# A change to a kernel

A Trainium2 kernel in raw Bass. Each change is traced through the code before it is run; then its result is given, and at the end why.

## The inputs

From the reference program:

~~~python
D_MODEL = 2048
BATCH = 1
SEQ = 256
DEPTH = 1
DA_HEADS = 4
DA_HD = 64
DA_W = DA_HEADS * 2 * DA_HD
SW_HEADS = 8
SW_KV = 2
SW_HD = 64
WINDOW = 128
SW_QW = SW_HEADS * SW_HD
SW_KW = SW_KV * SW_HD
MB_HEADS = 8
MB_HD = 64
MB_W = MB_HEADS * MB_HD
MB_BLOCK = 256
MB_TOPK = 3
MB_CHUNK = 32
Q_BLOCK = 128
N_BUCKETS = 32
MAX_DIST = 128
N_ATT_HEADS = DA_HEADS + SW_HEADS + MB_HEADS
N_BRANCH = 3
IN_W = 3 * DA_W + SW_QW + 2 * SW_KW + 3 * MB_W + N_BRANCH * D_MODEL
D_FF = 5632
CONV_W = 3
EPS = 1e-6
DEPTH_2 = 2
SB_HEADS = 8
SB_HEAD_DIM = 128
SB_WIDTH = SB_HEADS * SB_HEAD_DIM
POOL_WINDOWS = (2, 4, 8, 16)
POOL_GROUPS = len(POOL_WINDOWS)
POOL_WIDTH = D_MODEL - SB_WIDTH
POOL_GROUP_DIM = POOL_WIDTH // POOL_GROUPS
MIX_WIDTH = SB_WIDTH + POOL_WIDTH
EVEN_IN = 4 * SB_WIDTH + 2 * POOL_WIDTH
BLOCK_Q = 128
RWKV_HEAD_DIM = 64
RWKV_HEADS = D_MODEL // RWKV_HEAD_DIM
DECAY_LORA = 96
ICLR_LORA = 96
GN_EPS = 64e-5
L2_EPS = 1e-12
LN_EPS = 1e-5
N_EVEN = (DEPTH_2 + 1) // 2
def setup_inputs(seed=0):
    out = dict(first_inputs(seed))
    for name, value in second_inputs(seed + 1).items():
        if name != "x":
            out[name + "_2"] = value
    return out
def setup_inputs(seed=0):
    import zlib
    import numpy as np
    out = dict(_drawn_inputs(seed))
    spreads = {}
    factors = {'diff_subln_g': 3.129,
     'sinks': 5.254,
     'post_mix_g': 2.949,
     'pre_ffn_g': 3.091,
     'post_ffn_g': 4.315,
     'conv_b': 2.994,
     'od_w1_2': 8.0,
     'od_w2_2': 8.0,
     'od_a0_2': 7.562,
     'od_k_k_2': 23.03,
     'od_k_a_2': 4.981,
     'od_gn_w_2': 6.75,
     'od_gn_b_2': 25.304}
    for name, (base, spread) in spreads.items():
        noise = np.random.default_rng([zlib.crc32(name.encode()), seed]).standard_normal(out[name].shape)
        drawn = base * np.exp(spread * noise) if base else spread * noise
        out[name] = __import__('jax').numpy.asarray(drawn.astype(out[name].dtype))
    for name, factor in factors.items():
        out[name] = (out[name] * factor).astype(out[name].dtype)
    return out
~~~

## The kernel

This version passes the check below. Parts that the changes do not touch are left out, as marked.

~~~python
import math
from contextlib import ExitStack
import numpy as np
import concourse.bass as bass
from concourse import mybir
F32 = mybir.dt.float32
F32R = mybir.dt.float32r
ALU = mybir.AluOpType
ACT = mybir.ActivationFunctionType
AX = mybir.AxisListType
D = 2048
KT = D // 128
S = 256
D_FF = 5632
FT_TILES = D_FF // 128
PANEL = 512
EPS = 1e-6
LN_EPS = 1e-5
GN_EPS = 64e-5
NEG = -1e30
N_BUCKETS = 32
MAX_DIST = 128
N_HEADS_1 = 20
ALPHA = 4 ** 0.25
POOL_WINDOWS = (2, 4, 8, 16)
LORA = 96
# ... lines 27 to 70 left out
TABLE_WIDTHS = {}
def table_layout():
    at, out = 0, {}
    for name, a in constant_tables().items():
        out[name] = (at, a.shape[1])
        at += a.shape[1]
    return out, at
class Job:
    def __init__(self, name, weights, panels, chunks, stationary, looped):
        self.name, self.panels, self.chunks = name, panels, chunks
        self.weights = weights
        self.stationary = stationary
        self.looped = looped
        self.g0 = self.p0 = 0
    def place(self, g0, p0):
        self.g0, self.p0 = g0, p0
        return g0 + self.panels * self.chunks, p0 + self.panels
def build(nc, a, segments="ABCD"):
    ctx = ExitStack()
    tables, table_cols = table_layout()
    KB = 1024
    BASE = 16512
    PH = 87
    def at(name, shape, dt, kb):
        return nc.alloc_sbuf_tensor_at(name, shape, dt, offset=BASE + int(kb * KB))
    semaphores = {}
    def sem(name):
        if name not in semaphores:
            semaphores[name] = ctx.enter_context(nc.semaphore(name))
        return semaphores[name]
    def dram(name, shape):
        return nc.dram_tensor(name, shape, F32, kind="Internal").ap()
    def table(name):
        c, w = tables[name]
        return a["tables"][:, c:c + w]
# ... lines 106 to 108 left out
    X = at("X", [128, 2, D], F32, 64)
# ... lines 110 to 117 left out
    PS = [ctx.enter_context(nc.psum_tensor(f"bank{i}", [128, 512], F32)) for i in range(8)]
    jobs = []
    plan = {}
    def add_job(name, weights, panels, chunks, stationary, looped):
        j = Job(name, weights, panels, chunks, stationary, looped)
        g, p = (jobs[-1].g0 + jobs[-1].panels * jobs[-1].chunks,
                jobs[-1].p0 + jobs[-1].panels) if jobs else (0, 0)
        j.place(g, p)
        jobs.append(j)
        plan[name] = j
    def kview(w):
        return w.rearrange("(k p) n -> p k n", p=128)
    def chunk_of(g):
        for j in jobs:
            if g < j.g0 + j.panels * j.chunks:
                return j, (g - j.g0) // j.chunks, (g - j.g0) % j.chunks
        return None, 0, 0
    def width_of(g):
        j, p, _ = chunk_of(g)
        return 0 if j is None else j.weights(p)[3]
    def load_weights(sp):
        for j in jobs:
            def one(p, g, c, wait=True, slot=0):
                w, k0, col, width = j.weights(p)
                if wait:
                    sp.wait_ge(sem("w_low_made"), g - 3)
                sp.dma_start(raw[slot][:, :, 0:width],
                             w[:, k0 + 4 * c:k0 + 4 * c + 4, bass.ds(col, width)]
                             ).then_inc(sem(f"raw_loaded{slot}"), 16)
            if not j.looped:
                for p in range(j.panels):
                    for c in range(j.chunks):
# ... lines 150 to 168 left out
    def split_high(act, g, slot, width, first_uses):
        act.wait_ge(sem(f"raw_loaded{slot}"), first_uses)
        act.wait_ge(sem("w_used"), g - 1) if not (isinstance(g, int) and g < 2) else None
        act.activation(wh[slot % 2][:, :, 0:width], raw[slot][:, :, 0:width], ACT.Copy
                       ).then_inc(sem("w_high_made"), 1)
    def split_low(vec, g, slot, width):
        vec.wait_ge(sem("w_high_made"), g + 1)
        vec.tensor_tensor(wl[slot % 2][:, :, 0:width], raw[slot][:, :, 0:width],
                          wh[slot % 2][:, :, 0:width].bitcast(F32), ALU.subtract
                          ).then_inc(sem("w_low_made"), 1)
    def splits(eng, high, j, g_rel, count, i=None):
        for n in range(g_rel + 2, g_rel + 2 + count):
            g_static = j.g0 + n
            slot = g_static % 4
            if i is None:
                w = width_of(g_static)
                if not w:
                    continue
                if high:
                    split_high(eng, g_static, slot, w, 16 * (g_static // 4 + 1))
                else:
                    split_low(eng, g_static, slot, w)
            else:
                per = j.looped * j.chunks
                last = j.g0 + (j.panels // j.looped - 1) * per + n
                w = PANEL
                if not width_of(last):
                    raise ValueError("a looped job cannot end the stream")
                if high:
                    split_high(eng, i * per + g_static, slot, w, i * (4 * per) + 16 * (g_static // 4 + 1))
                else:
                    split_low(eng, i * per + g_static, slot, w)
    def splits_begin(eng, high):
        for g in range(2):
            slot = g % 4
            if high:
                split_high(eng, g, slot, width_of(g), 16)
            else:
                split_low(eng, g, slot, width_of(g))
    def panel_products(pe, j, p_static, g, P, ready=None):
        width = j.weights(p_static)[3]
        par = (j.p0 + (p_static if isinstance(p_static, int) else p_static[1])) % 2
        acc = [PS[2 * par + t] for t in range(2)]
        pe.wait_ge(sem("acc_free"), P + 1)
        for c in range(j.chunks):
            slot = (j.g0 + (p_static if isinstance(p_static, int) else p_static[1]) * j.chunks + c) % 4 % 2
            hi, lo, k0 = j.stationary(p_static, c)
            pe.wait_ge(sem("w_low_made"), g + (c + 1))
            for k in range(4):
                if ready is not None:
                    ready(c, k)
                for t in range(2):
# ... lines 221 to 227 left out
            mm.then_inc(sem("w_used"), 1)
    def evacuate(act, j, p_static, g_end, out, free=None):
        width = j.weights(p_static)[3]
        par = (j.p0 + (p_static if isinstance(p_static, int) else p_static[1])) % 2
        if free is not None:
            free()
        act.wait_ge(sem("w_used"), g_end)
        act.activation(out(0), PS[2 * par][:, 0:width], ACT.Copy)
        act.activation(out(1), PS[2 * par + 1][:, 0:width], ACT.Copy).then_inc(sem("acc_free"), 1)
    def run_pe(pe, j, ready_first=None, between=None):
        if not j.looped:
            for p in range(j.panels):
                r = ready_first if p == 0 else None
# ... lines 241 to 243 left out
            return
        if ready_first is not None:
            ready_first(None, None)
        with pe.Fori(0, j.panels // j.looped) as i:
            for q in range(j.looped):
                panel_products(pe, j, (i, q), i * (j.looped * j.chunks) + (j.g0 + q * j.chunks),
                               i * j.looped + (j.p0 + q))
    def run_act(act, j, out, free=None, post=None, each=None):
        if not j.looped:
            for p in range(j.panels):
                for c in range(p * j.chunks, (p + 1) * j.chunks):
                    splits(act, True, j, c, 1)
                    if each:
                        each(c)
                evacuate(act, j, p, j.g0 + (p + 1) * j.chunks, lambda t: out(p, t),
                         None if free is None else lambda: free(p))
                if post:
                    post(p)
            return
        per = j.looped * j.chunks
        with act.Fori(0, j.panels // j.looped) as i:
            for q in range(j.looped):
                splits(act, True, j, q * j.chunks, j.chunks, i)
                evacuate(act, j, (i, q), i * per + (j.g0 + (q + 1) * j.chunks),
                         lambda t: out((i, q), t), None if free is None else lambda: free((i, q)))
                if post:
                    post((i, q))
    def run_vec(vec, j, post=None, each=None):
        if not j.looped:
            for p in range(j.panels):
                for c in range(p * j.chunks, (p + 1) * j.chunks):
                    splits(vec, False, j, c, 1)
                    if each:
                        each(c)
# ... lines 278 to 280 left out
        with vec.Fori(0, j.panels // j.looped) as i:
            for q in range(j.looped):
                splits(vec, False, j, q * j.chunks, j.chunks, i)
                if post:
                    post((i, q))
    def panel_number(j, p):
        return j.p0 + p if isinstance(p, int) else p[0] * j.looped + (j.p0 + p[1])
    def panel_index(j, p):
        return p if isinstance(p, int) else p[0] * j.looped + p[1]
    class Turn:
        count = high = 0
        def __init__(self, tiles, split):
            self.tiles, self.split = tiles, split
            self.first, self.first_high = Turn.count, Turn.high
            Turn.count += tiles // 2
            Turn.high += tiles // 2 if split else 0
    Turn.count = Turn.high = 0
    def turn_pe(pe, turn, src, ready):
        for n in range(turn.tiles // 2):
            m = turn.first + n
            ready(n)
            if m >= 4:
                pe.wait_ge(sem("turned_read"), m - 3)
            for k in range(2):
                for t in range(2):
                    tr = pe.transpose(PS[4 + m % 4][:, 256 * k + 128 * t:256 * k + 128 * t + 128],
                                      src(2 * n + k, t), ident[:, :])
            tr.then_inc(sem("turned"), 1)
    def turn_high(act, turn, out, scale=None):
        for n in range(turn.tiles // 2):
            m = turn.first + n
            act.wait_ge(sem("turned"), m + 1)
            bank = PS[4 + m % 4]
            if scale is None or scale(2 * n) is None:
                act.activation(out[:, 2 * n:2 * n + 2, :], bank[:, :], ACT.Copy
                               ).then_inc(sem("x_high_made"), 1)
            else:
                act.activation(out[:, 2 * n, :], bank[:, 0:256], ACT.Copy, scale=scale(2 * n))
                act.activation(out[:, 2 * n + 1, :], bank[:, 256:512], ACT.Copy,
                               scale=scale(2 * n + 1)).then_inc(sem("x_high_made"), 1)
    def turn_low(vec, turn, hi, lo, scale=None):
        for n in range(turn.tiles // 2):
            m = turn.first + n
            vec.wait_ge(sem("x_high_made"), turn.first_high + n + 1)
            bank = PS[4 + m % 4]
            if scale is None or scale(2 * n) is None:
                vec.tensor_tensor(lo[:, 2 * n:2 * n + 2, :],
                                  bank[:, :].rearrange("p (k s) -> p k s", k=2),
# ... lines 329 to 337 left out
    def turned_ready(pe, turn):
        def ready(c, k):
            if c is None:
                pe.wait_ge(sem("turned_read"), turn.first + turn.tiles // 2)
            elif k % 2 == 0:
                pe.wait_ge(sem("turned_read"), turn.first + 2 * c + k // 2 + 1)
        return ready
    class Root:
        count = 0
        def __init__(self, col, width, n, eps):
            self.at = slice(col, col + width)
            self.n, self.eps = n, eps
            self.first = Root.count
            Root.count += 1
    Root.count = 0
    def root_vec_1(vec, r):
        vec.tensor_scalar(stat[:, r.at], stat[:, r.at], 1.0 / r.n, r.eps, ALU.mult, ALU.add
                          ).then_inc(sem("mean_made"), 1)
    def root_act(act, r):
        act.wait_ge(sem("mean_made"), r.first + 1)
        act.activation(stat[:, r.at], stat[:, r.at], ACT.Sqrt).then_inc(sem("root_made"), 1)
    def root_vec_2(vec, r):
        vec.wait_ge(sem("root_made"), r.first + 1)
        vec.reciprocal(stat[:, r.at], stat[:, r.at]).then_inc(sem("inverse_made"), 1)
        vec.wait_ge(sem("inverse_made"), r.first + 1)
    def square_sums(act, src, cols, junk, ready):
        ready()
        for t in range(2):
            op = act.activation(junk[:, t, :] if junk.shape[1] == 2 else junk[:, 0, :], src(t), ACT.Square,
                                accum_out=stat[:, cols + t:cols + t + 1])
            if t == 0 and junk.shape[1] == 1:
                op.then_inc(sem("square_half"), 1)
                SQ.act += 1
                act.wait_ge(sem("square_half"), SQ.act)
        op.then_inc(sem("squares_made"), 1)
    class SQ:
        act = 0
    XR = a["x"].rearrange("o (t p) d -> p (o t) d", p=128)
# ... lines 376 to 388 left out
    def start_pe(pe):
        pe.wait_ge(sem("start_loaded"), 16 * 8)
        pe.transpose(PS[4][:, 0:128], vec_in[:, :], ident[:, :])
        for i in range(4):
            tr = pe.transpose(PS[5][:, 88 * i:88 * i + 88], conv_in[:, i, :], ident[0:88, 0:88])
        tr.then_inc(sem("gains_turned"), 1)
        pe.wait_ge(sem("gains_ready"), 1)
    def start_vec(vec):
        vec.memset(small[:, :], 0.0).then_inc(sem("acc_free"), 2)
        vec.wait_ge(sem("gains_turned"), 1)
        vec.tensor_copy(gains[:, :], PS[4][:, 0:128])
        vec.tensor_copy(conv[:, :, :], PS[5][:, 0:352].rearrange("p (i k) -> p i k", i=4)
                        ).then_inc(sem("gains_ready"), 1)
    xh = at("a_h_high", [128, KT, S], F32R, PH)
    xl = at("a_h_low", [128, KT, S], F32R, PH + 16)
    PJ = at("a_proj", [128, 2, 3840], F32, PH + 56)
    FT = at("a_feature_rows", [128, 22, S], F32, PH + 32)
    KS = at("a_k_swapped", [128, 2, 128], F32, PH + 54)
    FB = [at(f"a_bias{i}", [128, 384], F32, PH + 86 + 1.5 * i) for i in range(4)]
    PR = [at(f"a_probs{i}", [128, 384], F32, PH + 92 + 1.5 * i) for i in range(2)]
    PT = [at(f"a_probs_turned{i}", [128, 384], F32, PH + 95 + 1.5 * i) for i in range(2)]
    TM = at("a_first_map", [128, 2, 128], F32, PH + 98)
# ... lines 411 to 417 left out
    XN = at("a_normed", [128, 2, D], F32, PH + 56)
    JK = at("a_squares", [128, 1, D], F32, PH + 104)
    yh = at("a_y_high", [128, 12, S], F32R, PH + 32)
    yl = at("a_y_low", [128, 12, S], F32R, PH + 44)
    GA = at("a_gates", [128, 2, 3 * D], F32, PH + 56)
    BR = [at(f"a_branch{i}", [128, 2, PANEL], F32, PH + 104 + 4 * i) for i in range(2)]
    BG = [at(f"a_gate_bias{i}", [128, PANEL], F32, PH + 112 + 2 * i) for i in range(2)]
    MX = at("a_mix", [128, 2, D], F32, PH)
    mh = at("a_mix_high", [128, KT, S], F32R, PH + 16)
    ml = at("a_mix_low", [128, KT, S], F32R, PH + 32)
    YA = at("a_out", [128, 2, D], F32, PH + 56)
    RA = at("a_out_gain", [128, D], F32, PH + 112)
    bias_rows = dram("bias_rows", [20, 384])
    QKV, GATES = 3840, 3840
    V_COL = {"a": 1024, "b": 2176, "c": 3328}
    if "A" in segments:
        w_in_v = kview(a["w_in"][0])
        add_job("qkv", lambda p: (w_in_v, 0, PANEL * p, PANEL if p < 7 else 256), 8, 4,
                lambda p, c: (xh, xl, 4 * c), 0)
        add_job("gates", lambda p: (w_in_v, 0, ((p if isinstance(p, int) else p[0] * 2 + p[1]) * PANEL) + GATES, PANEL),
                12, 4, lambda p, c: (xh, xl, 4 * c), 2)
        w_branch = [kview(a[n][0]) for n in ("w_oa", "w_ob", "w_oc")]
# ... lines 440 to 446 left out
    def units():
        out = [("a", h, h, m, 4 + h, V_COL["a"] + 128 * h, 128, 128 * h) for h in range(4) for m in range(2)]
        for h in range(8):
            kv = h // 4
            out.append(("b", 4 + h, 8 + h // 2, h % 2, 12 if kv == h % 2 else 13,
                        V_COL["b"] + 64 * kv, 64, 512 + 64 * h))
        out += [("c", 12 + h, 14 + h // 2, h % 2, 18 + h // 2, V_COL["c"] + 64 * h, 64, 1536 + 64 * h)
                for h in range(8)]
        return out
    U = units()
# ... lines 457 to 485 left out
    def ft_source(k, t):
        if k == 13:
            return KS[:, t, :]
        col = 128 * k if k < 8 else 1536 + 128 * (k - 8) if k < 12 else 2048 if k == 12 else 2304 + 128 * (k - 14)
        return PJ[:, t, col:col + 128]
# ... lines 491 to 497 left out
        def ft_ready(n):
            pe.wait_ge(sem("acc_free"), jq.p0 + jq.panels + 2)
            if n == 6:
                pe.wait_ge(sem("k_swapped"), 1)
# ... lines 502 to 537 left out
        def y_ready(n):
            pe.wait_ge(sem("y_made"), len(U))
            pe.wait_ge(sem("y_normed"), 1)
# ... lines 541 to 547 left out
    def a_act(act):
# ... lines 549 to 587 left out
        def gate(p):
            n, b = p // 3, p % 3
            col = b * D + n * PANEL
            act.wait_ge(sem("gate_biased"), 12)
            act.activation(GA[:, :, col:col + PANEL], GA[:, :, col:col + PANEL], ACT.Sigmoid)
            if p >= 2:
                act.wait_ge(sem("mix_made"), p - 1)
        run_act(act, jb, lambda p, t: BR[p % 2][:, t, :], free=gate)
        turn_high(act, TA_m, mh)
        run_act(act, plan["mix_out"], lambda p, t: YA[:, t, PANEL * p:PANEL * p + PANEL])
# ... lines 598 to 600 left out
    MAXES = []
# ... lines 602 to 605 left out
    def a_vec(vec):
# ... lines 607 to 686 left out
        def bias(p):
            P = panel_number(jg, p)
            vec.wait_ge(sem("acc_free"), P + 3)
            i, q = p
            vec.wait_ge(sem(f"gate_bias_loaded{q}"), i * 16 + 16)
            g = GA[:, :, bass.ds((i * 2 + q) * PANEL, PANEL)]
            vec.tensor_tensor(g, g, BG[q][:, :].unsqueeze(1).to_broadcast([128, 2, PANEL]), ALU.add
                              ).then_inc(sem("gate_biased"), 1)
        run_vec(vec, jg, bias)
        jb = plan["branches"]
        def mix(p):
            n, b = p // 3, p % 3
            vec.wait_ge(sem("acc_free"), jb.p0 + p + 3)
            g = GA[:, :, b * D + n * PANEL:b * D + n * PANEL + PANEL]
            m = MX[:, :, n * PANEL:n * PANEL + PANEL]
            if b == 0:
                vec.tensor_tensor(m, BR[p % 2][:, :, :], g, ALU.mult).then_inc(sem("mix_made"), 1)
            else:
                vec.tensor_tensor(BR[p % 2][:, :, :], BR[p % 2][:, :, :], g, ALU.mult).then_inc(sem("branch_gated"), 1)
                vec.wait_ge(sem("branch_gated"), 2 * n + b)
                vec.wait_ge(sem("mix_made"), p)
                vec.tensor_tensor(m, m, BR[p % 2][:, :, :], ALU.add).then_inc(sem("mix_made"), 1)
# ... lines 709 to 716 left out
    def add_normed(vec, y, col, row, done):
        for t in range(2):
            vec.scalar_tensor_tensor(out=y[:, t, :], in0=y[:, t, :], scalar=stat[:, col + t:col + t + 1],
                                     in1=row[:, :], op0=ALU.mult, op1=ALU.mult).then_inc(sem(done), 1)
        for t in range(2):
            vec.wait_ge(sem(done), t + 1)
            vec.tensor_tensor(X[:, t, :], X[:, t, :], y[:, t, :], ALU.add).then_inc(sem(done), 1)
    OUTR = a["out"].rearrange("o (t p) d -> p (o t) d", p=128)
# ... lines 725 to 728 left out
    BN = at("b_normed", [128, 2, D], F32, PH + 48)
    JB = at("b_squares", [128, 1, D], F32, PH + 104)
    fh = at("b_ff_high", [128, FT_TILES, S], F32R, PH + 32)
    fl = at("b_ff_low", [128, FT_TILES, S], F32R, PH + 76)
    UP = [at(f"b_up{q}", [128, 2, PANEL], F32, 64 + 4 * q) for q in range(2)]
    CV = [at(f"b_conv{q}", [128, 4, S], F32, 72 + 4 * q) for q in range(2)]
    CW = at("b_taps", [128, 2, 4, 4], F32, 86.5)
    YB = at("b_out", [128, 2, D], F32, PH)
    RB = at("b_out_gain", [128, D], F32, PH + 16)
    x_kept = dram("x_kept", [S, D])
    XKEPT = x_kept.rearrange("(t p) d -> p t d", p=128)
    if "B" in segments:
        w_up_v, w_down_v = kview(a["w_up"][0]), kview(a["w_down"][0])
        add_job("up", lambda p: (w_up_v, 0, p[0] * PANEL + D_FF * p[1] if not isinstance(p, int) else 0, PANEL),
                22, 4, lambda p, c: (bh, bl, 4 * c), 2)
        add_job("down", lambda p: (w_down_v, 0, PANEL * p, PANEL), 4, 11, lambda p, c: (fh, fl, 4 * c), 0)
        TB_h = Turn(16, True)
        RT_b, RT_f = Root(12, 2, D, EPS), Root(14, 2, D, EPS)
    ROUNDS = 11
    def b_pool(gp):
        gp.wait_ge(sem("mix_added"), 4) if "A" in segments else gp.wait_ge(sem("x_loaded"), 16)
        gp.dma_start(XKEPT, X[:, :, :]).then_inc(sem("x_kept"), 16)
        gp.wait_ge(sem("ff_low_made"), ROUNDS)
        gp.wait_ge(sem("x_kept"), 16)
        gp.dma_start(X[:, :, :], XKEPT).then_inc(sem("x_back"), 16)
        gp.dma_start(RB[:, :], a["post_ffn_g"][0].partition_broadcast(128)).then_inc(sem("ffn_gain_loaded"), 16)
    def b_pe(pe):
        turn_pe(pe, TB_h, lambda k, t: BN[:, t, 128 * k:128 * k + 128], lambda n: pe.wait_ge(sem("b_normed"), 1))
        j = plan["up"]
        turned_ready(pe, TB_h)(None, None)
        def turn_up(i, q, first=False):
            pe.wait_ge(sem("acc_free"), i * 2 + (j.p0 + q + 3))
            for b in range(2):
                if not first:
                    pe.wait_ge(sem("convolved"), i * 4 + (2 * q + b - 3))
                bank = PS[4 + 2 * q + b]
                for k in range(2):
                    for t in range(2):
                        f = 2 * b + k
                        tr = pe.transpose(bank[:, 256 * k + 128 * t:256 * k + 128 * t + 128],
                                          UP[q][:, t, 128 * f:128 * f + 128], ident[:, :])
                tr.then_inc(sem("up_turned"), 1)
        def products(i, q):
            panel_products(pe, j, (i, q), i * 8 + (j.g0 + q * 4), i * 2 + (j.p0 + q))
        products(0, 0)
        products(0, 1)
        turn_up(0, 0, True)
        products(1, 0)
        turn_up(0, 1, True)
        products(1, 1)
        turn_up(1, 0)
        with pe.Fori(2, ROUNDS) as i:
            products(i, 0)
            turn_up(i - 1, 1)
            products(i, 1)
            turn_up(i, 0)
        turn_up(ROUNDS - 1, 1)
        run_pe(pe, plan["down"], lambda c, k: pe.wait_ge(sem("ff_low_made"), c + 1) if k == 0 else None)
    def b_act(act):
        square_sums(act, lambda t: X[:, t, :], 12, JB,
                    lambda: act.wait_ge(sem("mix_added"), 4) if "A" in segments else act.wait_ge(sem("x_loaded"), 16))
        root_act(act, RT_b)
        turn_high(act, TB_h, bh, lambda k: gains[:, 16 + k:17 + k])
        j = plan["up"]
        act.wait_ge(sem("x_kept"), 16)
        def some_splits(i, q, first, count):
            at = q * 4 + first
            splits(act, True, j, at, count, i) if not isinstance(i, int) else splits(act, True, j, i * 8 + at, count)
        def panel(i, q, free, first=0):
            some_splits(i, q, first, 4 - first)
            if free:
                act.wait_ge(sem("up_turned"), i * 4 + (2 * q - 2))
            evacuate(act, j, (i, q), i * 8 + (j.g0 + 4 * q + 4), lambda t: UP[q][:, t, :])
        def last_tap(i, q):
            act.wait_ge(sem("taps_ready"), i * 2 + (q + 1))
            for b in range(2):
                act.wait_ge(sem("up_turned"), i * 4 + (2 * q + b + 1))
                for k in range(2):
                    f = 2 * b + k
                    op = act.activation(CV[q][:, f, :], PS[4 + 2 * q + b][:, 256 * k:256 * k + 256], ACT.Identity,
                                        scale=CW[:, q, 2, f:f + 1], bias=CW[:, q, 3, f:f + 1])
                op.then_inc(sem("last_tap"), 1)
        def gelu(i):
            act.wait_ge(sem("convolved"), i * 4 + 2)
            act.activation(CV[0][:, :, :], CV[0][:, :, :], ACT.Gelu_apprx_tanh).then_inc(sem("gelu_made"), 1)
        def high(i):
            act.wait_ge(sem("ff_made"), i + 1)
            act.activation(fh[:, bass.ds(i * 4, 4), :], CV[1][:, :, :], ACT.Copy).then_inc(sem("ff_high_made"), 1)
        def gate_tap(i, free):
            if free:
                act.wait_ge(sem("ff_made"), i)
            last_tap(i, 0)
        def value_tap(i, free):
            if free:
                act.wait_ge(sem("ff_low_made"), i)
            last_tap(i, 1)
        panel(0, 0, False)
        panel(0, 1, False)
        gate_tap(0, False)
        panel(1, 0, True)
        value_tap(0, False)
        gelu(0)
        panel(1, 1, True)
        high(0)
        gate_tap(1, True)
        with act.Fori(2, ROUNDS) as i:
            panel(i, 0, True)
            value_tap(i - 1, True)
            some_splits(i, 1, 0, 1)
            gelu(i - 1)
            panel(i, 1, True, 1)
            high(i - 1)
            gate_tap(i, True)
        value_tap(ROUNDS - 1, True)
        gelu(ROUNDS - 1)
        high(ROUNDS - 1)
        jd = plan["down"]
        run_act(act, jd, lambda p, t: YB[:, t, PANEL * p:PANEL * p + PANEL])
        square_sums(act, lambda t: YB[:, t, :], 14, JB2, lambda: act.wait_ge(sem("acc_free"), jd.p0 + 4 + 2))
        root_act(act, RT_f)
    JB2 = at("b_squares_out", [128, 1, D], F32, PH + 24)
    def b_vec(vec):
        vec.wait_ge(sem("squares_made"), SQB)
        root_vec_1(vec, RT_b)
        root_vec_2(vec, RT_b)
        for t in range(2):
            op = vec.tensor_scalar(BN[:, t, :], X[:, t, :], stat[:, 12 + t:13 + t], None, ALU.mult)
        op.then_inc(sem("b_normed"), 1)
        turn_low(vec, TB_h, bh, bl, lambda k: gains[:, 16 + k:17 + k])
        j = plan["up"]
        def panel(i, q, first=0, count=4):
            at = q * 4 + first
            splits(vec, False, j, at, count, i) if not isinstance(i, int) else splits(vec, False, j, i * 8 + at, count)
        def taps(i, q, free):
            if free:
                vec.wait_ge(sem("last_tap"), i * 4 + (2 * q - 2))
            src = conv[:, :, bass.ds(i * 4 + 44 * q, 4)]
            vec.tensor_copy(CW[:, q, :, :], src).then_inc(sem("taps_ready"), 1)
            vec.wait_ge(sem("taps_ready"), i * 2 + (q + 1))
        def older_taps(i, q, between=None):
            for b in range(2):
                if b and between:
                    between()
                vec.wait_ge(sem("last_tap"), i * 4 + (2 * q + b + 1))
                for k in range(2):
                    f = 2 * b + k
                    for lag in (1, 2):
                        src = PS[4 + 2 * q + b][:, 256 * k:256 * k + 256 - lag]
                        c = CV[q][:, f, lag:256]
                        op = vec.scalar_tensor_tensor(out=c, in0=src, scalar=CW[:, q, 2 - lag, f:f + 1], in1=c,
                                                      op0=ALU.mult, op1=ALU.add)
                        if lag == 1:
                            op.then_inc(sem("tap_added"), 1)
                            vec.wait_ge(sem("tap_added"), i * 8 + (4 * q + f + 1))
                op.then_inc(sem("convolved"), 1)
        def product(i):
            vec.wait_ge(sem("gelu_made"), i + 1)
            vec.wait_ge(sem("convolved"), i * 4 + 4)
            vec.tensor_tensor(CV[1][:, :, :], CV[1][:, :, :], CV[0][:, :, :], ALU.mult).then_inc(sem("ff_made"), 1)
        def low(i):
            vec.wait_ge(sem("ff_high_made"), i + 1)
            vec.tensor_tensor(fl[:, bass.ds(i * 4, 4), :], CV[1][:, :, :], fh[:, bass.ds(i * 4, 4), :].bitcast(F32),
                              ALU.subtract).then_inc(sem("ff_low_made"), 1)
        def gate(i, free, between=None):
            taps(i, 0, free)
            older_taps(i, 0, between)
        def value(i, free, between=None):
            taps(i, 1, free)
            older_taps(i, 1, between)
            product(i)
        panel(0, 0)
        panel(0, 1)
        gate(0, False)
        panel(1, 0)
        value(0, False)
        panel(1, 1)
        low(0)
        gate(1, True)
        with vec.Fori(2, ROUNDS) as i:
            panel(i, 0)
            taps(i - 1, 1, True)
            older_taps(i - 1, 1)
            panel(i, 1, 0, 1)
            product(i - 1)
            panel(i, 1, 1, 3)
            low(i - 1)
            gate(i, True)
# ... lines 916 to 924 left out
    SQB = 4 if "A" in segments else 1
    ch = at("c_x_high", [128, KT, S], F32R, PH)
    cl = at("c_x_low", [128, KT, S], F32R, PH + 16)
    PC = at("c_proj", [128, 2, 6144], F32, PH + 32)
    FC = at("c_feature_rows", [128, 16, S], F32, PH + 80)
    SP = [at(f"c_softplus{i}", [128, 384], F32, PH + 96 + 1.5 * i) for i in range(2)]
    TC = [at(f"c_log{i}", [128, 384], F32, PH + 99 + 1.5 * i) for i in range(2)]
    WT = [at(f"c_weights{i}", [128, 384], F32, PH + 102 + 1.5 * i) for i in range(2)]
# ... lines 933 to 936 left out
    before = at("c_before", [128, 128], F32, PH + 116)
    hidden = at("c_hidden", [128, 128], F32, PH + 116.5)
    PL = at("c_pooled", [128, 8, S], F32, PH + 80)
    WP = at("c_pool_weights", [128, 2, 4, 256], F32, PH + 88)
    YC = at("c_out", [128, 2, D], F32, PH + 80)
    LN = at("c_norm_rows", [128, 2, D], F32, PH + 96)
    if "C" in segments:
        w_ev = kview(a["ev_w_in_2"][0])
        add_job("even_in", lambda p: (w_ev, 0, (p if isinstance(p, int) else p[0] * 2 + p[1]) * PANEL, PANEL),
                12, 4, lambda p, c: (ch, cl, 4 * c), 2)
        w_eo = kview(a["ev_w_out_2"][0])
        add_job("even_out", lambda p: (w_eo, 0, PANEL * p, PANEL), 4, 4, lambda p, c: (ch, cl, 4 * c), 0)
        TC_x, TC_f, TC_m = Turn(16, True), Turn(16, False), Turn(16, True)
    def diagonal(x):
        return x[:, :].rearrange("p (b s) -> p b s", b=3)[:, 0:3:2, :]
    def c_ready(e):
        if "B" in segments:
            e.wait_ge(sem("ffn_added"), 4)
        else:
            e.wait_ge(sem("x_loaded"), 16)
# ... lines 957 to 964 left out
        gp.dma_start(before[:, :], table("before")).then_inc(sem("c_loaded"), 16)
# ... lines 966 to 1101 left out
    NORMS = {}
    def norm_act(act, n):
        n = n if "C" in segments else 0
        act.wait_ge(sem("variance_ready"), n + 1)
        act.activation(nstat[:, 94:96], nstat[:, 94:96], ACT.Sqrt).then_inc(sem("deviation_made"), 1)
    def norm_vec(vec, y, rows, loaded, job, done, n):
        n = n if "C" in segments else 0
        steps = [9 * n]
        def step(op):
            steps[0] += 1
            op.then_inc(sem("norm_step"), 1)
        def behind(k=0):
            vec.wait_ge(sem("norm_step"), steps[0] - k)
# ... lines 1115 to 1137 left out
        for i, f in enumerate((ALU.mult, ALU.add)):
            for t in range(2):
                behind(1 if i == 0 or t == 0 else 0)
                op = vec.tensor_tensor(X[:, t, :], X[:, t, :], rows[:, i, :], f)
                if i == 0:
# ... lines 1143 to 1149 left out
    MT = at("d_mixed", [128, KT, S], F32, PH + 32)
    dh = [at(f"d_high{i}", [128, KT, S], F32R, PH + 48 + 32 * i) for i in range(2)]
    dl = [at(f"d_low{i}", [128, KT, S], F32R, PH + 64 + 32 * i) for i in range(2)]
    DS = [at(f"d_staged{i}", [128, 2, PANEL], F32, PH + 112 + 4 * i) for i in range(2)]
    LW = [at(f"d_lora_in{i}", [128, KT, LORA], F32, PH + 80 + 6 * i) for i in range(2)]
    TH = at("d_lora", [LORA, 2, S], F32, 84)
    GW = 256
    GROUPS = D // GW
    RKVG = [[at(f"d_{n}{i}", [128, 2, GW], F32, (PH, PH + 8, 0)[i] + 2 * k) for k, n in enumerate("rkvg")]
            for i in range(3)]
    ROWS = [at(f"d_rows{i}", [128, 5, GW], F32, PH + 16 + 5 * i) for i in range(2)]
    GN_ROWS = [at(f"d_norm_rows_of{i}", [128, 2, GW], F32, (PH + 26, PH + 28, 8)[i]) for i in range(3)]
    ROW_NAMES = ("od_w0_2", "od_a0_2", "od_k_k_2", "od_k_a_2", "od_r_k_2", "od_gn_w_2", "od_gn_b_2")
    W0, A0, KK, KA, RK, GNW, GNB = range(7)
    W2 = [at(f"d_lora_out{i}", [LORA, 2, GW], F32, PH + 30 + 2 * i) for i in range(2)]
    KH = [at(f"d_key{i}", [128, 2, GW], F32, PH + 34 + 2 * i) for i in range(2)]
    NEG_B = [at(f"d_minus_b{i}", [128, 2, GW], F32, PH + 38 + 2 * i) for i in range(2)]
    FR = [at(f"d_feature_rows{i}", [128, 4, 512], F32, PH + 42 + 8 * i) for i in range(2)]
    MBK = [at(f"d_products{i}", [128, 2, 2, 4, 256], F32, (PH + 58, 16)[i]) for i in range(2)]
    MB, MK = [[[MBK[i][:, kind, t, :, :] for t in range(2)] for i in range(2)] for kind in range(2)]
    tk, tw, ta, tq, tr, te, tn, tb = [at(f"d_t{i}", [128, 2, GW], F32, PH + 74 + 2 * i) for i in range(8)]
    XI = [at(f"d_inverse{t}", [128, 4, 128], F32, PH + 90 + 2 * t) for t in range(2)]
    XT = [[at(f"d_inverse_turned{i}{t}", [128, 4, 128], F32, (PH + 94, 10)[i] + 2 * t) for t in range(2)]
          for i in range(2)]
    YI = [at(f"d_step{t}", [128, 4, 128], F32, PH + 98 + 2 * t) for t in range(2)]
    DR = [at(f"d_right{t}", [128, 4, 64], F32, PH + 102 + t) for t in range(2)]
    SA = [at(f"d_removed{t}", [128, 4, 64], F32, PH + 104 + t) for t in range(2)]
    OO = at("d_o", [128, 2, GW], F32, PH + 106)
# ... lines 1178 to 1180 left out
    D_TABLES = 11 * 128 + 2
# ... lines 1182 to 1187 left out
    DSM = at("d_small", [128, 3, 64], F32, PH + 118.5)
    OT = at("d_gated", [128, 2, D], F32, 64)
    oh = at("d_o_high", [128, KT, S], F32R, PH + 42)
    ol = at("d_o_low", [128, KT, S], F32R, PH + 58)
    YD = at("d_out", [128, 2, D], F32, PH)
    LD = at("d_norm_rows", [128, 2, D], F32, PH + 16)
# ... lines 1194 to 1196 left out
    C = math.exp(-0.5)
# ... lines 1198 to 1205 left out
    STEPS = {
# ... lines 1207 to 1226 left out
    def mark(section, step, n):
        return n * len(STEPS[section]) + (STEPS[section].index(step) + 1)
    def await_step(eng, section, step, n):
        eng.wait_ge(sem(section), mark(section, step, n))
    def by_head(x):
        return x[:, :, :].rearrange("p t (h e) -> p (t h) e", e=64)
    def wide(col, n=64):
        return col.unsqueeze(2).to_broadcast([128, 8, n])
    def row(n, i):
        r = ROWS[n % 2][:, i, :] if i < GNW else GN_ROWS[n % 3][:, i - GNW, :]
        return r.unsqueeze(1).to_broadcast([128, 2, GW])
# ... lines 1238 to 1259 left out
    def loaded(eng, n):
        eng.wait_ge(sem(f"group_loaded{n % 3}"), 16 * 13 * (n // 3 + 1))
# ... lines 1262 to 1375 left out
    def score_parts():
        return [(t, p, h) for t in range(2) for p in range(2) for h in range(2)]
    def score_pe(pe, n, parts=range(8)):
        par = n % 2
        await_step(pe, "prep_act", "turned3", n)
        for j in parts:
            t, p, h = score_parts()[j]
            if j >= 2:
                await_step(pe, "score_vec", str(j - 2), n)
            f = FR[par][64 * h:64 * h + 64, 2 * t + p, :]
            for kind in range(2):
                mm = pe.matmul(PS[6 + h][:, 256 * kind:256 * kind + 256], f[:, 256 + 128 * kind:384 + 128 * kind],
                               f[:, 0:256], start=True, stop=True)
            mm.then_inc(sem("score_pe"), 1)
    def score_vec(vec, n, parts=range(8)):
        for j in parts:
            t, p, h = score_parts()[j]
            await_step(vec, "score_pe", str(j), n)
            vec.tensor_tensor(MBK[n % 2][:, :, t, 2 * p + h, :], PS[6 + h][:, :].rearrange("p (m s) -> p m s", m=2),
                              both[:, :].unsqueeze(1).to_broadcast([128, 2, 256]), ALU.mult
                              ).then_inc(sem("score_vec"), 1)
    def bcast4(m):
        return m.unsqueeze(1).to_broadcast([128, 4, 128])
    def four(bank):
        return PS[bank][:, :].rearrange("p (h s) -> p h s", h=4)
# ... lines 1401 to 1443 left out
    def level_pool(gp, n):
        inc = lambda op: op.then_inc(sem("level_pool"), 1)
        for t in range(2):
            x = XT[n % 2][t]
            await_step(gp, "score_vec", str(4 * t + 3), n)
            inc(gp.tensor_tensor(x[:, :, :], MB[n % 2][t][:, :, 0:128], bcast4(lev0t[:, :]), ALU.mult))
            await_step(gp, "level_pool", f"m{t}", n)
            inc(gp.tensor_tensor(x[:, :, :], x[:, :, :], bcast4(ident[:, :]), ALU.add))
# ... lines 1452 to 1456 left out
        def right(t):
            for p in range(2):
                c = 256 * t + 128 * p
                if t == 1:
                    pe.matmul(PS[4][:, c:c + 128], FR[par][:, 2 + p, 0:128], U0[:, p, :], start=True, stop=True)
                for h in range(2):
                    op = pe.matmul(PS[4][:, c + 64 * h:c + 64 * h + 64], mk[t][:, 2 * p + h, 0:128],
                                   v[:, t, 128 * p + 64 * h:128 * p + 64 * h + 64], start=(t == 0), stop=True,
                                   skip_group_check=True)
            inc(op)
        def solve(t):
            for h in range(4):
                c = 256 * (1 - t) + 64 * h
                op = pe.matmul(PS[4][:, c:c + 64], x[t][:, h, :], DR[t][:, h, :], start=True, stop=True)
            inc(op)
        def outputs(t):
            for p in range(2):
                c = 256 * t + 128 * p
                if t == 1:
                    pe.matmul(PS[5][:, c:c + 128], FR[par][:, 2 + p, 128:256], U0[:, p, :], start=True, stop=True)
                for h in (2 * p, 2 * p + 1):
                    out = PS[5][:, 256 * t + 64 * h:256 * t + 64 * h + 64]
                    pe.matmul(out, mk[t][:, h, 128:256], v[:, t, 64 * h:64 * h + 64], start=(t == 0), stop=True,
                              skip_group_check=True)
                    op = pe.matmul(out, mb[t][:, h, 128:256], SA[t][:, h, :], start=False, stop=True,
                                   skip_group_check=True)
            inc(op)
        if part == 1:
            await_step(pe, "level_vec", "6T1", n)
            right(0)
        if part == 2:
            await_step(pe, "state_act", "d0", n)
            solve(0)
        if part == 3:
            await_step(pe, "state_act", "s0", n)
            for p in range(2):
                c = slice(128 * p, 128 * p + 128)
                pe.matmul(PS[4][:, c], KH[par][:, 0, c], v[:, 0, c], start=True, stop=False)
                op = pe.matmul(PS[4][:, c], NEG_B[par][:, 0, c], SA[0][:, 2 * p:2 * p + 2, :], start=False, stop=True)
            inc(op)
            if n >= 1:
                await_step(pe, "state_act", "o", n - 1)
            outputs(0)
        if part == 4:
            await_step(pe, "state_vec", "u1", n)
            right(1)
        if part == 5:
            await_step(pe, "state_act", "d1", n)
            solve(1)
        if part == 6:
            await_step(pe, "state_act", "s1", n)
            outputs(1)
    def state_act(act, n, part):
        inc = lambda op: op.then_inc(sem("state_act"), 1)
        if part in (1, 4):
            t = part // 4
            await_step(act, "state_pe", f"d{t}", n)
            inc(act.activation(DR[t][:, :, :], PS[4][:, 256 * t:256 * t + 256].rearrange("p (h e) -> p h e", h=4), ACT.Copy))
        if part in (2, 5):
            t = part // 5
            await_step(act, "state_pe", f"s{t}", n)
            c = 256 * (1 - t)
            inc(act.activation(SA[t][:, :, :], PS[4][:, c:c + 256].rearrange("p (h e) -> p h e", h=4), ACT.Copy))
        if part == 6:
            await_step(act, "state_pe", "o1", n)
            if n >= 1:
                await_step(act, "post_pool", "out", n - 1)
            inc(act.activation(OO[:, :, :], PS[5][:, :].rearrange("p (t n) -> p t n", t=2), ACT.Copy))
    def state_vec(vec, n, part):
        if part != 3:
            return
        await_step(vec, "state_pe", "u", n)
        vec.wait_ge(sem("state_cleared"), 1)
        for h in range(2):
            q = slice(64 * h, 64 * h + 64)
            f = DSM[q, n % 3, 8:10].unsqueeze(2).to_broadcast([64, 2, 64])
            src = PS[4][q, 0:256].rearrange("p (k e) -> p k e", k=2)[:, :, 64 * h:64 * h + 64]
            vec.tensor_tensor(U0[q, :, 64 * h:64 * h + 64], src, f, ALU.mult).then_inc(sem("state_vec"), 1)
    STATE_AT = {h: h for h in range(1, 7)}
    PREP_AT = {3: 1, 5: 2, 6: 3, 7: 4, 8: 5, 9: 6}
    POST_AT = {7: 1, 8: 2, 9: 3, 10: 4}
    SCORE_AT = {10: range(0, 3), 11: range(3, 6), 12: range(6, 8)}
    def pipeline(eng, level, state, prep, post, score):
        for part in range(1, 7):
            prep(eng, 0, part)
        score(eng, 0, range(8))
        for n in range(GROUPS + 1):
            if n < GROUPS:
                level(eng, n, 0, "Y")
            for half in range(1, 13):
                if n < GROUPS:
                    level(eng, n, (half + 1) // 2, "ZY"[half % 2])
                if n >= 1 and half in STATE_AT:
                    state(eng, n - 1, STATE_AT[half])
                if n + 1 < GROUPS and half in PREP_AT:
                    prep(eng, n + 1, PREP_AT[half])
                if n >= 1 and half in POST_AT:
                    post(eng, n - 1, POST_AT[half])
                if n + 1 < GROUPS and half in SCORE_AT:
                    score(eng, n + 1, SCORE_AT[half])
    def idle(*args):
        pass
    def post_act(act, n, part):
        par = n % 2
        if part == 1:
            act.activation(RKVG[n % 3][3][:, :, :], RKVG[n % 3][3][:, :, :], ACT.Silu).then_inc(sem("post_act"), 1)
        if part == 2:
            await_step(act, "post_vec", "centre", n)
            act.activation(P1[:, :, :], OO[:, :, :], ACT.Square).then_inc(sem("post_act"), 1)
        if part == 3:
            await_step(act, "post_vec", "eps", n)
            act.activation(DSM[:, n % 3, 32:40], DSM[:, n % 3, 32:40], ACT.Sqrt).then_inc(sem("post_act"), 1)
    def post_vec(vec, n, part):
        par = n % 2
        inc = lambda op: op.then_inc(sem("post_vec"), 1)
        m, w = DSM[:, n % 3, 24:32], DSM[:, n % 3, 32:40]
        if part == 1:
            await_step(vec, "state_act", "o", n)
            inc(vec.tensor_reduce(m, by_head(OO), AX.X, ALU.add))
            await_step(vec, "post_vec", "sum", n)
            inc(vec.tensor_scalar(m, m, 1.0 / 64, None, ALU.mult))
            await_step(vec, "post_vec", "mean", n)
            inc(vec.tensor_tensor(by_head(OO), by_head(OO), wide(m), ALU.subtract))
        if part == 2:
            await_step(vec, "post_act", "squares", n)
            inc(vec.tensor_reduce(w, by_head(P1), AX.X, ALU.add))
            await_step(vec, "post_vec", "var", n)
            inc(vec.tensor_scalar(w, w, 1.0 / 64, GN_EPS, ALU.mult, ALU.add))
        if part == 3:
            await_step(vec, "post_act", "root", n)
            inc(vec.reciprocal(w, w))
            await_step(vec, "post_vec", "inverse", n)
            inc(vec.tensor_tensor(by_head(OO), by_head(OO), wide(w), ALU.mult))
# ... lines 1590 to 1604 left out
    def d_ready(e):
        if "C" in segments:
            e.wait_ge(sem("even_normed"), 2)
        else:
            e.wait_ge(sem("x_loaded"), 16)
    MU = {"r": 0, "w": 1, "k": 2, "v": 3, "a": 4, "g": 5}
    ORDER = "rwakvg"
    GEMMS = "rkvg"
# ... lines 1613 to 1627 left out
        first = tables["level0"][0]
# ... lines 1629 to 1638 left out
        def lora(i):
            pe.wait_ge(sem("lora_loaded"), 32)
            pe.wait_ge(sem("mixed"), 4 * (2 + i))
            for k in range(KT):
                mm = pe.matmul(PS[4 + i][0:LORA, 0:S], LW[i][:, k, :], MT[:, k, :], start=(k == 0), stop=(k == KT - 1))
            mm.then_inc(sem("lora_products"), 1)
# ... lines 1645 to 1654 left out
    def d_act(act):
        def high(n, i):
            k = slice(4 * i, 4 * i + 4)
            act.wait_ge(sem("mixed"), 4 * (0, 3, 4, 5)[n] + i + 1)
            act.activation(dh[n % 2][:, k, :], MT[:, k, :], ACT.Copy).then_inc(sem("mix_high_made"), 1)
# ... lines 1660 to 1667 left out
        stores = [0]
        def free(p):
            if stores[0] >= 2:
                act.wait_ge(sem(f"rkvg_stored{p % 2}"), 16 * (stores[0] // 2))
            stores[0] += 1
        def lora(i):
            act.wait_ge(sem("lora_products"), i + 1)
            act.activation(TH[:, i, :], PS[4 + i][0:LORA, 0:S], ACT.Tanh if i == 0 else ACT.Copy
                           ).then_inc(sem("lora_hidden"), 1)
        for n, name in enumerate(GEMMS):
            def post(p, n=n):
                if n == 0 and p in (1, 2):
                    lora(p - 1)
            def each(c, n=n):
                first = 12 if n == 0 else 5
                if n < 3 and first <= c < first + 4:
                    high(n + 1, c - first)
            run_act(act, plan["odd_" + name], lambda p, t: DS[p % 2][:, t, :], free, post, each)
        pipeline(act, idle, state_act, prep_act, post_act, idle)
        turn_high(act, TD_o, oh)
# ... lines 1688 to 1690 left out
        def shift(i):
            k = slice(4 * i, 4 * i + 4)
            vec.wait_ge(sem("turned_read"), TD_x.first + 2 * i + 2)
            vec.tensor_tensor(xx[:, k, 1:S], xT[:, k, 0:S - 1], xT[:, k, 1:S], ALU.subtract)
            vec.tensor_scalar(xx[:, k, 0:1], xT[:, k, 0:1], -1.0, None, ALU.mult).then_inc(sem("shift_made"), 1)
        def mixed(name, i):
            if name in "ak":
                vec.wait_ge(sem("lora_products"), "ak".index(name) + 1)
            for k in range(4 * i, 4 * i + 4):
                c = 32 + 16 * MU[name] + k
                op = vec.scalar_tensor_tensor(out=MT[:, k, :], in0=xx[:, k, :], scalar=gains[:, c:c + 1],
                                              in1=xT[:, k, :], op0=ALU.mult, op1=ALU.add)
            op.then_inc(sem("mixed"), 1)
        def low(n, i):
            k = slice(4 * i, 4 * i + 4)
            vec.wait_ge(sem("mix_high_made"), 4 * n + i + 1)
            vec.tensor_tensor(dl[n % 2][:, k, :], MT[:, k, :], dh[n % 2][:, k, :].bitcast(F32), ALU.subtract
                              ).then_inc(sem("mix_low_made"), 1)
# ... lines 1709 to 1718 left out
            def each(c, n=n):
                if n == 0:
                    if c < 12:
                        mixed("wak"[c // 4], c % 4)
                    else:
                        low(1, c - 12)
                elif n < 3 and c < 4:
                    mixed(GEMMS[n + 1], c)
                elif n < 3 and 5 <= c < 9:
                    low(n + 1, c - 5)
# ... lines 1729 to 1737 left out
        def _(sp):
            load_weights(sp)
            name, n = last[segments[-1]]
            sp.wait_ge(sem(name), n)
            sp.dma_start(OUTR, X[:, :, :]).then_inc(sem("stored"), 16)
            sp.wait_ge(sem("stored"), 16)
        @block.tensor
        def _(pe):
            start_pe(pe)
            for s in segments:
                segs[s][0](pe)
        @block.scalar
        def _(act):
            start_act(act)
            splits_begin(act, True)
            for s in segments:
                segs[s][1](act)
        @block.vector
        def _(vec):
            start_vec(vec)
            splits_begin(vec, False)
            for s in segments:
                segs[s][2](vec)
        @block.gpsimd
        def _(gp):
            for s in segments:
                segs[s][3](gp)
    ctx.close()
INPUTS = ["x", "rel_bias_table", "w_in", "b_gate", "lam_q1", "lam_k1", "lam_q2", "lam_k2", "diff_subln_g",
# ... lines 1767 to 1771 left out
def make(inputs, segments="ABCD"):
# ... lines 1773 to 1775 left out
    for name in INPUTS:
        v = np.ascontiguousarray(inputs[name])
        arrays[f"in_{name}"] = v
        args[name] = nc.dram_tensor(f"in_{name}", v.shape, mybir.dt.from_np(v.dtype), kind="ExternalInput").ap()
    tables = np.concatenate([v for v in constant_tables().values()], axis=1)
    arrays["in_tables"] = np.ascontiguousarray(tables)
    args["tables"] = nc.dram_tensor("in_tables", tables.shape, F32, kind="ExternalInput").ap()
    args["out"] = nc.dram_tensor("out_0", (1, S, D), F32, kind="ExternalOutput").ap()
    build(nc, args, segments)
    return nc, arrays
def kernel(**inputs):
    from concourse.bass_utils import run_bass_kernel_spmd
    nc, arrays = make(inputs)
    r = run_bass_kernel_spmd(nc, [arrays], core_ids=[0])
    return r.results[0]["out_0"]
~~~

## The check

Each version is built for the chip and then run in the instruction-level simulator with its race detector on. The run must end, and the outputs must be finite and agree with the reference within bounds. A version can fail by a data race, a semaphore race, a deadlock, NaN or inf, wrong values, a read of memory that it has not written, or a refusal by the build. The simulator fills memory that was never written with NaN and refuses most reads of bytes that still belong to an earlier tile.

## Change 1, to the kernel above

~~~diff
--- before.py
+++ after.py
@@ -791,11 +791,8 @@
         turn_high(act, TB_h, bh, lambda k: gains[:, 16 + k:17 + k])
         j = plan["up"]
         act.wait_ge(sem("x_kept"), 16)
-        def some_splits(i, q, first, count):
-            at = q * 4 + first
-            splits(act, True, j, at, count, i) if not isinstance(i, int) else splits(act, True, j, i * 8 + at, count)
-        def panel(i, q, free, first=0):
-            some_splits(i, q, first, 4 - first)
+        def panel(i, q, free):
+            splits(act, True, j, q * 4, 4, i) if not isinstance(i, int) else splits(act, True, j, i * 8 + q * 4, 4)
             if free:
                 act.wait_ge(sem("up_turned"), i * 4 + (2 * q - 2))
             evacuate(act, j, (i, q), i * 8 + (j.g0 + 4 * q + 4), lambda t: UP[q][:, t, :])
@@ -834,9 +831,8 @@
         with act.Fori(2, ROUNDS) as i:
             panel(i, 0, True)
             value_tap(i - 1, True)
-            some_splits(i, 1, 0, 1)
             gelu(i - 1)
-            panel(i, 1, True, 1)
+            panel(i, 1, True)
             high(i - 1)
             gate_tap(i, True)
         value_tap(ROUNDS - 1, True)
@@ -1533,9 +1529,9 @@
             src = PS[4][q, 0:256].rearrange("p (k e) -> p k e", k=2)[:, :, 64 * h:64 * h + 64]
             vec.tensor_tensor(U0[q, :, 64 * h:64 * h + 64], src, f, ALU.mult).then_inc(sem("state_vec"), 1)
     STATE_AT = {h: h for h in range(1, 7)}
-    PREP_AT = {3: 1, 5: 2, 6: 3, 7: 4, 8: 5, 9: 6}
-    POST_AT = {7: 1, 8: 2, 9: 3, 10: 4}
-    SCORE_AT = {10: range(0, 3), 11: range(3, 6), 12: range(6, 8)}
+    PREP_AT = {2: 1, 4: 2, 5: 3, 6: 4, 7: 5, 8: 6}
+    POST_AT = {8: 1, 10: 2, 11: 3, 12: 4}
+    SCORE_AT = {9: range(0, 2), 10: range(2, 4), 11: range(4, 6), 12: range(6, 8)}
     def pipeline(eng, level, state, prep, post, score):
         for part in range(1, 7):
             prep(eng, 0, part)
~~~

### Trace

1. Hunks in order.
 - Hunk 1 (`b_act`): `some_splits` goes. `panel(i, q, free)` issues four high splits and then `evacuate`. Touched: `wh`, `raw`, `w_high_made`, `w_used`.
 - Hunk 2 (`b_act` loop): `some_splits(i, 1, 0, 1)` ahead of `gelu(i - 1)` goes, and `panel(i, 1, True)` makes all four splits after it. Touched: `CV[0]`, `gelu_made`, `w_high_made`.
 - Hunk 3 (`pipeline` tables): prep halves 3,5,6,7,8,9 become 2,4,5,6,7,8. Post halves 7,8,9,10 become 8,10,11,12. Score goes from three slots at 10,11,12 to four at 9,10,11,12. Touched: prep's buffers, `PS[4]` to `PS[7]`, `MBK`, `OO`, `P1`, `DSM`, `RKVG`.

2. Names and arguments of hunk 1. The printed callers are `panel(0, 0, False)`, `panel(0, 1, False)`, `panel(1, 0, True)`, `panel(1, 1, True)`, `panel(i, 0, True)` and `panel(i, 1, True)`. None passes a fourth argument, and no printed call to `some_splits` remains. With integer i the start is `i * 8 + q * 4`, giving 0, 4, 8, 12 with count 4. With a loop variable it is `q * 4`, count 4, with `i`. The old pair gave 1 + 3 chunks at the same indices, so each g is still split once and `w_high_made` gets the same total.

3. Can the moved `gelu` form a cycle with the Vector queue?
 - For i = 2, ScalarE runs splits (2,0), evacuates, `value_tap(1)`, `gelu(1)`, four splits of (2,1), evacuates, `high(1)`, `gate_tap(2)`.
 - VectorE runs low splits (2,0), `taps(1,1)`, `older_taps(1,1)`, one low split of (2,1), `product(1)`, three low splits, `low(1)`, `gate(2)`.
 - `gelu(1)` waits `convolved` >= 1*4+2 = 6. `gate(0)`, `value(0)` and `gate(1)` give 2+2+2 = 6, all ahead of the loop.
 - `older_taps(1, 1)` waits `last_tap` 7 and 8, which `value_tap(1)` posts before `gelu(1)`.
 - The first low split of (2,1) waits `w_high_made` >= g+1, now after `gelu(1)`, which needs nothing from that low split.
 - `product(1)` waits `gelu_made` >= 2, already issued.
 Every wait looks backwards, so no cycle closes.

4. PE beside it. `products(2,0)`, `turn_up(1,1)`, `products(2,1)`, `turn_up(2,0)`. `value_tap(1)` needs `up_turned` 7 and 8 from `turn_up(1,1)`. That turn waits for the evacuation of (1,1) and for `convolved` >= 1*4+2+b-3 = 3 and 4, both past. `products(2,1)` waits `w_low_made`, which comes after ScalarE's splits. The high split's `w_used` >= g-1 asks for chunks two back; for chunk 0 of (2,1) that is within `products(2,0)`. At i = 10 the offsets are identical. The loader's `w_low_made` wait of g-3 is also unaffected.

5. Does moving `gelu` race on `CV[0]`? It reads and writes `CV[0]` after `convolved` covers the q=0 taps. `product` reads it behind `gelu_made`, and `gate_tap(i)` overwrites it behind `ff_made` >= i. The splits touch `raw` and `wh` only. All the orders on `CV[0]` are semaphores that the hunk keeps.

6. Coverage of the tables. Prep parts 1 to 6 occur once; post parts 1 to 4 once; score ranges 0-1, 2-3, 4-5, 6-7 cover eight. `range(1, 13)` includes 12, so post 4 and the last score run. In the last trip n = GROUPS = 8 only state and post of group 7 run. In trip n = 0 there is only level 0, prep 1 and score 1. The counted `mark` values stay right because each section keeps its own order on every engine.

7. Score against prep. `score_pe` waits `prep_act` "turned3"; prep part 6 sits at half 8 and score 0 at half 9. With two parts per half, score 2 waits `score_vec` "0", issued by VectorE at half 9. Score 4 waits "2" at half 10, and score 6 waits "4" at half 11. Within one half, PE 9 does 0,1 and VectorE follows, so bank `PS[6 + h]` is read before the write two parts later. No stall closes on itself.

8. `MBK[(n+1)%2]` is the half that state of n-1 reads. For n = 3, state 2 reads `MBK[0]` last in `outputs(1)` at half 6 on PE. `score_pe` for group 4 follows on the same queue at half 9, and `score_vec` waits on it. The Trainium skill's TensorE page states that matmuls complete in program order, so the read has ended before the write.

9. Is `XT`, `SA`, `DR` or `OO` hit? `state_act` part 6 waits `post_pool` "out" of the previous group before writing `OO`. With post 4 now at half 12 of the earlier trip, that is still ahead of half 6 of the next. For n = 4, state 3 waits "out" 2, issued in trip 3. `P1`: the square of group m waits "centre" m, behind `state_act` "o" m, behind `post_pool` "out" m-1. State keeps its halves, so the other three keep their producers.

10. Post against state. For n = 3, post 1 of group 2 (half 8) needs "o" of group 2 at half 6. Part 2 at half 10 waits "centre" and "squares", part 3 at 11 waits "eps" and "root", part 4 at 12. Post order is the same on all engines, so a later half cannot starve an earlier one. `DSM[:, n % 3]` and `RKVG[n % 3]` rotate by three. Post n-1 at half 12 and prep n+2 at half 2 of the next trip name the same third (n+2 = n-1 mod 3). Can prep overwrite it early? On ScalarE and VectorE prep follows post in queue order. `loaded(eng, n)` gates the group's data, but the DMA's issue in `group_loads` is left out. Its guard cannot be read here.

11. Prep against state, the closest neighbour. State n-1 and prep n+1 share parity. State reads `KH[par]` and `NEG_B[par]` at part 3 (half 3) and `FR[par]` at parts 4 and 6. Prep 1 moves from half 3, where on VectorE it followed `state_vec`'s `await_step(vec, "state_pe", "u", n)`, to half 2, ahead of it. Does prep 1 write `KH` or `NEG_B`? `prep_vec`, `prep_pool` and `prep_act` are left out, so this is not settled. From part 2 (half 4) on, VectorE still comes after that "u" wait. For `FR`, part 4 now shares half 6 with state 6, and `state` is called before `prep`, so PE's reads and ScalarE's "o1" wait still precede it. Part 3, now at half 5, falls before the "o1" wait; what it writes is not printed.

12. Possible cycle there: a hidden prep 3 wait on "o1" at half 5 would need PE to reach half 6, where `outputs(1)` waits "s1". ScalarE posts "s1" in state 5 at half 5, ahead of its prep 3. That particular wait has no printed cycle.

13. Weighing. The split and gelu move closes fully: the counts are unchanged and every wait points back. The table shift keeps section orders, the coverage and the printed hand-offs. The riskiest new access is prep 1 of n+1 moved ahead of state part 3 of n-1. From part 2 on, VectorE is held by `await_step(vec, "state_pe", "u", n)`; for part 1 the lines are left out, and a race there is the main remaining possibility. No printed line fails, so the forecast is a pass.

Verdict before the run: it passes the check (chance of passing: 73 in 100).

### Result

The version passed the check.

## Why change 1 passed

A near version deadlocked:

~~~text
DeadlockException: Deadlock detected!
simulate(): machine quiescent with 15 timeline(s) still parked — deadlock:
  Core 0: SP waits for PL, PL waits for SP.
  The program has branches, so an instruction said to be still to come may never run.
  Core 0: SP is stuck at I-852 (DMACopy, kernel.py:1242): post_pool (Sem112) is 1 and must be >= 5. PL I-15334 (TensorTensor, kernel.py:1590) wo
~~~

From that version to this one:

~~~diff
--- before.py
+++ after.py
@@ -1529,8 +1529,8 @@
             src = PS[4][q, 0:256].rearrange("p (k e) -> p k e", k=2)[:, :, 64 * h:64 * h + 64]
             vec.tensor_tensor(U0[q, :, 64 * h:64 * h + 64], src, f, ALU.mult).then_inc(sem("state_vec"), 1)
-    STATE_AT = {h: h + 1 for h in range(0)} or {2 * h - 1: h for h in range(1, 7)}
-    PREP_AT = {3: 1, 5: 2, 6: 3, 7: 4, 8: 5, 9: 6}
-    POST_AT = {11: 1, 12: 2}
-    SCORE_AT = {10: range(0, 3), 11: range(3, 6), 12: range(6, 8)}
+    STATE_AT = {h: h for h in range(1, 7)}
+    PREP_AT = {2: 1, 4: 2, 5: 3, 6: 4, 7: 5, 8: 6}
+    POST_AT = {8: 1, 10: 2, 11: 3, 12: 4}
+    SCORE_AT = {9: range(0, 2), 10: range(2, 4), 11: range(4, 6), 12: range(6, 8)}
     def pipeline(eng, level, state, prep, post, score):
         for part in range(1, 7):
~~~

The tightest place is buffer reuse by thirds. `loaded` waits for a group's loads on `group_loaded{n % 3}`, and post 4 of group g now runs at half 12 of trip g+1. Prep 1 of group g+3 runs at half 2 of trip g+2 and names the same third of `RKVG` and `DSM`. ScalarE's printed call passes both to `pipeline`, so post comes first on that queue; the other engines' calls are left out. `POST_AT = {8: 1, 10: 2, 11: 3, 12: 4}` therefore keeps all four post parts in the trip before that prep.

The near version had `POST_AT = {11: 1, 12: 2}`. Parts 3 and 4 were never called, so their increments never came. Its message shows an SP DMACopy held on `post_pool` at 1, needing 5, while PL waits for SP. That copy is likely a group load, and PL likely stands at an operation waiting for it; the message is cut off at its TensorTensor and `group_loads` is not printed.

The rule comes from the code: `mark` counts every step of a section per group, so a part left out leaves later waits unreachable. The split and gelu move keeps the same splits, and `gelu(1)` needs only `convolved` 6, all posted before the loop.

On a chip. No chip run of this version is shown, and a pass in the simulator leaves that open.

The trace in hindsight. The forecast was right. Step 6 decided it: post parts 1 to 4 each occur once and half 12 is included in `range(1, 13)`. Step 10 placed post before prep of the same third.

Step 4 looked at the wrong chunk: "for chunk 0 of (2,1) that is within `products(2,0)`". `splits` starts at `g_rel + 2`, so the first split of `panel(2, 1)` is chunk 2 of (2,1). Its `w_used` >= g-1 needs chunk 0 of `products(2,1)`. That chunk was split in `panel(2, 0)`, so the wait still points back.

Steps 10, 11 and 12 rested on left-out lines. The pass settles for the simulator the doubts about prep 1 at half 2 and about the load guard; the message shows SP does wait on `post_pool`.

To carry over. When a part-to-slot table of a software pipeline changes, check that every part number is still called, because semaphore marks count every step, and that the last part that uses a buffer precedes the prep that reuses it.
